# A change to a kernel

A Trainium2 kernel in raw Bass. Each change is traced through the code before it is run; then its result is given, and at the end why.

## The inputs

From the reference program:

~~~python
D_MODEL = 1024
BATCH = 1
SEQ = 512
DEPTH = 2
GRID_W = 64
CTX_LEN = 256
HEAD_DIM = 64
D_CONV = 512
CONV_K = 31
NA_HEADS = 8
NA_MAX_ROWS = 8
NA_COLS = 16
WA_HEADS = 8
WA_KV_HEADS = 2
WA_WINDOW = 128
WA_BLOCK = 128
ROPE_BASE = 10000.0
EPS = 1e-6
D_NA = NA_HEADS * HEAD_DIM
D_WA = WA_HEADS * HEAD_DIM
D_WA_KV = WA_KV_HEADS * HEAD_DIM
SPLIT_SIZES = (2 * D_CONV, D_CONV, D_NA, D_NA, D_NA, D_NA, D_WA, D_WA_KV, D_WA_KV, D_WA, 3 * D_MODEL)
D_IN = sum(SPLIT_SIZES)
SPLIT_POINTS = tuple(int(v) for v in np.cumsum(SPLIT_SIZES)[:-1])
SPLIT_STARTS = (0,) + SPLIT_POINTS
N_MIXERS = 2
LRU_WIDTH = 1280
LRU_BLOCKS = 10
LRU_BLOCK_W = LRU_WIDTH // LRU_BLOCKS
LRU_CONV = 4
LRU_C = 8.0
N_HEADS = 16
N_KV = 4
GROUP = N_HEADS // N_KV
N_BRANCH = 3
CMP_BLOCK = 32
CMP_STRIDE = 16
CMP_HIDDEN = 256
SEL_BLOCK = 64
N_SELECT = 8
WINDOW = 512
Q_BLOCK = 64
FORCED_BONUS = 1e4
NEG = -1e30
Q_COLS = N_HEADS * HEAD_DIM
KV_COLS = 2 * N_KV * HEAD_DIM
D_FF = 3072
FFN_CONV = 3
def setup_inputs(seed=0):
    out = dict(first_inputs(seed))
    for name, value in second_inputs(seed + 1).items():
        if name != "x":
            out[name + "_2"] = value
    return out
def setup_inputs(seed=0):
    import zlib
    import numpy as np
    out = dict(_drawn_inputs(seed))
    spreads = {}
    factors = {'norm_g': 8.0,
     'b_ada': 3.615,
     'conv_b': 8.0,
     'cln_g': 8.0,
     'cln_b': 8.0,
     'na_q_norm': 8.0,
     'na_k_norm': 8.0,
     'na_rpb': 8.0,
     'wa_q_norm': 8.0,
     'wa_k_norm': 8.0,
     'wa_sink': 8.0,
     'lru_gate_b_2': 180.096,
     'nsa_cmp_b1_2': 64.0,
     'ffn_conv_b_2': 30.648,
     'lru_norm_g_2': 64.0,
     'lru_conv_b_2': 64.0,
     'lru_gate_w_2': 47.424,
     'lru_a_param_2': 62.04,
     'nsa_norm_g_2': 8.0,
     'nsa_w_in_2': 3.337,
     'nsa_cmp_pos_2': 8.0,
     'nsa_cmp_w1_2': 5.437,
     'nsa_cmp_w2_2': 4.496,
     'nsa_w_out_2': 3.132,
     'ffn_norm_g_2': 8.0,
     'lru_w_in_2': 8.0,
     'lru_conv_w_2': 8.0,
     'lru_w_out_2': 8.0}
    for name, (base, spread) in spreads.items():
        noise = np.random.default_rng([zlib.crc32(name.encode()), seed]).standard_normal(out[name].shape)
        drawn = base * np.exp(spread * noise) if base else spread * noise
        out[name] = jnp.asarray(drawn.astype(out[name].dtype))
    for name, factor in factors.items():
        out[name] = (out[name] * factor).astype(out[name].dtype)
    return out
~~~

## The kernel

This version passes the check below. Parts that the changes do not touch are left out, as marked.

~~~python
import itertools
import math
from contextlib import ExitStack
import numpy as np
import concourse.bass as bass
from concourse import mybir
F32 = mybir.dt.float32
F32R = mybir.dt.float32r
ALU = mybir.AluOpType
ACT = mybir.ActivationFunctionType
AX = mybir.AxisListType
S = 512
# ... lines 13 to 36 left out
def listed(keys):
    out = []
    for k in keys:
        if isinstance(k, list):
            out += listed(k)
        elif k is not None:
            out.append(k)
    return out
class Events:
    def __init__(self, make):
        self.make, self.sems, self.known = make, {}, None
        self.begin()
    def begin(self):
        self.count, self.latest, self.at, self.seen = {}, {}, {}, {}
    def again(self):
        self.known = self.at
        self.begin()
# ... lines 54 to 57 left out
    def did(self, name, *keys, by=1):
        n = self.count[name] = self.count.get(name, 0) + by
        self.latest[name.split("_")[0]] = (name, n)
        for k in keys:
            self.at.setdefault(k, []).append((name, n))
        return self.sem(name), by
    def here(self, who, key):
        if who in self.latest:
            self.at.setdefault(key, []).append(self.latest[who])
    def due(self, who, *keys):
        need, seen = {}, self.seen.setdefault(who, {})
        for k in listed(keys):
            for name, n in (self.known[k] if self.known is not None else ()):
                if n > seen.get(name, 0):
                    need[name] = seen[name] = n
        return [(self.sem(name), n) for name, n in sorted(need.items())]
class Ring:
# ... lines 75 to 77 left out
        self.slot, self.after = {}, {}
    def take(self, name):
        i = self.idle.pop(0)
        self.slot[name], self.after[name] = i, self.free[i]
    def release(self, name, *keys):
        i = self.slot[name]
        assert i not in self.idle
        self.idle.append(i)
# ... lines 86 to 88 left out
    def lend(self, which):
        assert all(i in self.idle for i in which)
# ... lines 91 to 98 left out
        self.banks, self.free, self.held, self.after = banks, free, {}, {}
    def take(self, name, which):
        self.held[name] = which
        self.after[name] = listed([self.free[i] for i in which])
# ... lines 103 to 109 left out
class Inert:
# ... lines 111 to 115 left out
    def preload_act_table_set(self, *a): return self
# ... lines 117 to 126 left out
def in_turn(tasks):
    under_way = []
    for g in tasks:
        next(g)
        under_way = [a for a in under_way if next(a, "end") != "end"] + [g]
    while under_way:
        under_way = [a for a in under_way if next(a, "end") != "end"]
R768 = [(0, 512, 0), (512, 256, 512)]
R512 = [(0, 512, 0)]
NTK, RX = (NT, S), (R768, R512)
# ... lines 137 to 142 left out
def window(br, t):
    if t >= 4:
        return []
    if br:
        lo, hi = max(t - 1, 0), min(t + 2, 4)
        return [(128 * lo, 128 * (hi - lo), 128)]
    return [(384, 128, 0), (0, 128, 128)] if t == 3 else [(128 * t, 256, 0)]
TAPS = ((124, 6), (62, 3))
# ... lines 151 to 165 left out
KEEP = {
    ('vt', ('av', 0, 0, 0)): 7,
    ('max', 0, 0, 0, 0, 3): 9,
    ('st', 0, 0, 0, 0, 3): 3,
    ('vt', ('av', 0, 0, 2)): 7,
    ('lin', ('cg', 0, 0, 0), 0, 'w_in0', 8, 8): 10,
    ('max', 0, 1, 0, 0, 2): 4,
    ('max', 0, 1, 2, 0, 0): 4,
    ('max', 0, 1, 3, 0, 0): 4,
# ... lines 175 to 183 stand in the diff
}
# ... lines 185 to 191 stand in the diff
class Plan:
    def __init__(self, PS, STAT, T, U):
        self.pairs, self.stat = Ring(PS), Ring(STAT)
        self.tmp = self.T_ring = Ring(T)
        self.W, self.wj, self.parts = [], {}, {}
        self.steps, self.sub = {}, {}
        self.orders, self.banks, self.pts = {}, {}, {}
        self.begin()
        for L in range(2):
# ... lines 201 to 206 left out
    def chunk(self, name, part, args):
        self.wj[name, part] = len(self.W)
        self.W.append(args)
    def linear(self, name, parts):
        self.pairs.take(name)
        self.parts[name] = parts
        for i, (args, _) in enumerate(parts):
# ... lines 214 to 248 left out
    def begin(self):
# ... lines 250 to 296 left out
            self.pairs.release(("ca", L, m), ("glu", L, m))
            self.tmp.release(("csg", L, m), ("glu", L, m))
            if (L, m) == (1, 2):
                for x in ("y", "v", "a"):
                    self.tmp.release((BORDER, x), ("hlc", 7))
    def branch(self, L, br):
        cq, ck, cv, cg = (3584, 4096, 4224, 4352) if br else (1536, 2048, 2560, 3072)
        cm = 4864 + 1024 * (1 + br)
# ... lines 305 to 310 stand in the diff
            nm = (kind, L, br, m)
            if kind == "av":
                return {8: [("vev", nm)], 10: [("vt", nm)], 12: [("vout", nm)]} if br else {8: [("vev", nm)]}
            if kind == "ag":
# ... lines 315 to 320 stand in the diff
            if L and br and kind == "aq" and m:
                return {8: [("nrm1", nm)], 12: [("nrm2", nm)], 14: [("nrm3", nm)], 18: [("rot", nm)], 20: [("rot2", nm)]}
            if br:
                c[15] = [("rot", nm)]
                c[16] = [("rot2", nm)]
            return c
        def tops(p, f):
            return [("max", L, br, p, f, j) for j in range(len(maxima(L, br)))]
        def rows(p, f):
            return [("tr", L, br, p, f, half) for half in range(2 if L == 0 else 1)]
        def used(p, f, among, after, pin):
            out = []
            for i in range(nst + 1):
                if i < nst:
                    out.append(("st", L, br, p, f, i))
                if i == 1 and br:
                    out.append(("es", L, br, p, f))
                if i == 1:
                    out.append(None)
                if i:
                    out.append(("pv", L, br, p, f, i - 1))
                if i == after and among:
                    out.append(pin)
                if i >= after:
                    out += among[i - after:i - after + 1]
            return out + among[nst + 1 - after:] + ([("sink", L, br, p, f)] if br else []) + [("fin", L, br, p, f)]
        def heads(p):
            if p < 0:
# ... lines 349 to 355 stand in the diff
            units = sum(isinstance(u, tuple) for u in extra)
            hold = sum(u is None for u in extra)
            held = min(1.0, 0.6 * (last - first) / max(hold, 1))
            when, t, n = {}, first, len(steps)
            for i, u in enumerate(extra):
                if u is None:
                    t, hold = t + held, hold - 1
                elif isinstance(u, int):
                    t = max(t, u)
                else:
                    t, units = t + max(0.0, last - t - held * hold) / units, units - 1
                    when.setdefault(min(n, int(t + 0.5)), []).append(u)
            out = []
            for i in range(n):
                out += [steps[i]] + at.pop(i + 1, []) + when.pop(i + 1, [])
            assert not when
            return out, {k - n: v for k, v in at.items()}
        def tapped(units, every, late=False):
            out, n = [], -every if late else 0
            for u in units:
                out.append(u)
                if u[0] == "lin" and not br:
                    n += 1
                    if n > 0 and int(n / every) > int((n - 1) / every) and taps:
                        out.append(taps.pop())
            return out
        taps = [("taps", L)] * (TAPS[L][0] - 2 * (3 - L) * TAPS[L][1])
        order, late = [], {}
        for ph in range(5):
            if ph == 0:
                chunks = [("ak", 0, ck), ("aq", 0, cq), ("av", 0, cv)] + ([] if br else [("ak", 1, ck)])
# ... lines 387 to 397 stand in the diff
                    at.setdefault(len(steps) + k, []).extend(v)
                steps += lin(kind, m, col) if kind != "cm" else conv_mixed(m)
            n = len(steps)
            if ph == 0:
                at.setdefault(12 if br else 1, []).insert(0, ("set", L, br))
            if ph and not br:
                at.setdefault(1, []).append(("vt", ("av", L, br, ph - 1)))
                at.setdefault(1, []).append(("vout", ("av", L, br, ph - 1)))
            for f in range(2):
                to = [("out", (kind, L, br, q), f) for kind in ("ak", "aq") for q in [ph - f if ph > 1 else ph] if q < 4 and (kind == "aq" or not br or q == 0)]
# ... lines 408 to 414 stand in the diff
        if L == 0 and br:
            order[4:4] = [("modend", L, 2)]
        order += [("split", ("ag", L, br, m)) for m in range(4)]
        spots = iter(range(-2, 30))
        def beside(steps):
            out, half_ = list(steps), len(steps) // 2
            if L == 0 and not br and (i := next(spots)) >= 0:
                out[half_:half_] = tick(i)
# ... lines 423 to 428 stand in the diff
            nm = ("pj", L, br, m)
            return [("lin", nm, k, f"w_proj_{'c' if br else 'b'}{L}", m, 4) for k in range(4)] + [("pjev", nm)]
        if br:
            for m in range(1 if L else 4, 5):
                order += merge(m)
            for m in range(8):
                order += proj(m) + (merge(m + 5) if m < 3 else [])
                order += [("yhl", L, k) for k in range(2 * m - 8, 2 * m - 6) if k >= 0]
# ... lines 437 to 443 stand in the diff
        for m in range(4):
# ... lines 445 to 452 stand in the diff
                order += beside([("lin", nm, k, f"w_proj_a{L}", m - 1, 4) for k in range(4)] + [("paev", nm)])
        return order + (tick(30) + tick(31) if L == 0 else [])
    def attn(self, L, br):
        order = self.orders[L, br] = self.branch(L, br)
        for i in (2, 3):
            assert i in self.pairs.idle
        lent = self.pairs.lend([2, 3])
# ... lines 460 to 464 left out
        for u in order:
            kind, nm = u[0], u[1]
            if kind == "lin":
                if u[2] == 0:
                    woven = nm[0] in ("ak", "aq", "av", "ag") or nm[0] == "mg" and nm[3] < 3 and not br
# ... lines 470 to 498 left out
            elif kind in ("gev", "mgev"):
                tmp.take((nm, "g"))
                pairs.release(nm, (nm, "g"))
            elif kind == "pjev":
                pairs.release(nm, ("yp",) + nm[1:] if br else ("y", L, 0, nm[3]))
                tmp.release((("mg",) + nm[1:], "g"), ("y", L, 2 * br, nm[3]))
            elif kind == "paev":
                pairs.release(nm, ("yc",) + nm[1:])
                tmp.release((("cm",) + nm[1:], "g"), ("y", L, 1, nm[3]))
            elif kind == "cgev":
# ... lines 509 to 515 left out
            elif kind == "ln0":
                tmp.take(("csq", L, 0))
            elif kind == "ln1":
# ... lines 519 to 524 left out
            elif kind == "lnv":
                pairs.take(("var", L))
            elif kind == "ln2":
                self.rsqrt(("ln", L), ("var", L))
            elif kind == "ln3":
# ... lines 530 to 544 left out
            elif kind == "pv":
# ... lines 546 to 548 left out
                pt.release(("st",) + u[1:], ("pv",) + u[1:])
            elif kind == "fin":
                B.release(("o",) + u[1:], ("fin",) + u[1:])
            elif kind == "gate":
                if u[4] == 1:
                    tmp.release((("ag", L, br, u[3]), "g"), ("gated", L, br, u[3], 0), ("gated", L, br, u[3], 1))
# ... lines 555 to 578 left out
    def ffn(self, i, sq):
        self.root_held(sq)
        for m in range(24):
            a, b = ("fa", i, m), ("fb", i, m)
            self.linear(a, [((f"ffn_in{i}", m, 0, 1024, 1), list(range(8)))])
            self.tmp.take((a, "pa"))
            self.pairs.release(a, (a, "pa"))
            self.tmp.take((a, "u"))
            self.tmp.release((a, "pa"), (a, "conv"))
# ... lines 588 to 591 left out
    def recur(self, m):
        nm = ("rx", m)
        self.linear(nm, [(("lru_in", 10 + m, 0, 1024, 1), list(range(8)))])
        self.tmp.take((nm, "pa"))
        self.pairs.release(nm, (nm, "pa"))
        self.tmp.take((nm, "xc"))
        self.tmp.release((nm, "pa"), (nm, "xc"))
# ... lines 599 to 605 left out
        nm = ("ry", m)
# ... lines 607 to 635 left out
    def unit(self, *u):
# ... lines 637 to 687 left out
        elif u[0] == "sum":
# ... lines 689 to 697 left out
        elif u[0] == "pv":
# ... lines 699 to 703 left out
    def most(self, n):
        for _ in range(n):
            i = self.nmax
            if i > 0:
                self.unit("sum", i - 1)
# ... lines 709 to 719 left out
    def nsa_projections(self):
        at = {(2, 4): [("const",)], (5, 3): [("gt", ("n", 20))], (5, 5): [("gl", 0)], (5, 7): [("gl", 1)], (6, 1): [("gl", 2)], (6, 3): [("gl", 3)],
              (12, 4): [("hid", 0)], (13, 0): [("c2", 0)], (13, 4): [("c2out", 0)], (16, 2): [("hid", 1)], (16, 6): [("c2", 1)], (17, 0): [("c2out", 1)]}
        for kv, i in ((0, 9), (1, 12)):
            for j in range(4):
                at.setdefault((i, 1 + 2 * j), []).append(("rr", kv, j))
        for kv, where in enumerate((((10, 2), (10, 6), (11, 2), (11, 6)), ((13, 2), (14, 2), (15, 2), (15, 6)))):
            for i, w in enumerate(where):
                at.setdefault(w, []).append(("w1", kv, i // 2, i % 2))
        for qt in range(4):
            for step, u in ((6, ("c1", qt, 0)), (7, ("c1", qt, 1)), (7, ("cadd", qt, 0)), (8, ("cadd", qt, 1)), (9, ("cexp", qt)), (14, ("ct", qt)), (15, ("cpt", qt))):
                at.setdefault((16 + qt + step // 8, step % 8), []).append(u)
        turns = [0, 1, 12, 16, 20, 2, 3, 8, 9, 4, 10, 11, 5, 13, 6, 7, 17, 14, 15, 18, 19]
        for i, m in enumerate(turns):
            if m in VALUES:
                at.setdefault((i + 1, 3), []).append(("vt", ("n", m)))
                at.setdefault((i + 1, 5), []).append(("vout", ("n", m)))
            elif m < 8 or m in KEYS:
                for f in range(2):
                    at.setdefault((i + 1, f), []).append(("high", m, f))
                    at.setdefault((i + 1, 1 + 2 * f), []).append(("low", m, f))
        share = 0.0
        for i, m in enumerate(turns):
            for k in range(8):
# ... lines 744 to 748 left out
                for u in at.pop((i, k), []):
# ... lines 750 to 764 left out
    def nsa_scores(self):
        parts = [(g, qt, b, kt) for g in range(4) for qt in range(4) for b in range(2) for kt in range(qt + 1)]
        share, n = 0.0, len(parts)
        for i in range(n + 2):
# ... lines 769 to 784 left out
            if i % 2:
                for g, qt, b, kt in parts[max(i - 3, 0):i - 1]:
                    self.unit("pv", g, qt, b, kt)
                    if b == 0 and kt == 0:
                        self.unit("cv", g, qt)
                    if b == 1 and kt == qt:
                        self.unit("ev", g, qt)
def build(nc, t, out):
# ... lines 793 to 795 left out
    with ctx:
        X = sb("X", [128, 8, S])
        RAW = [sb(f"RAW{i}", [128, 1024]) for i in range(NRAW)]
        WH = [sb(f"WH{i}", [128, 1024], F32R) for i in range(NSPL)]
        WL = [sb(f"WL{i}", [128, 1024], F32R) for i in range(NSPL)]
# ... lines 801 to 818 left out
        HH, HL, Y, CC, CSG, APD, CGH, CGL = ([None, None] for _ in range(8))
        OO, QA, QB, KA, KB, VV, QG, PT, AGH, AGL = ({} for _ in range(10))
        MKR, IDR, RC, ER, BS, BT = ([None, None] for _ in range(6))
        for L in range(2):
            with ExitStack() as lay:
                ntk = NTK[L]
                HH[L] = sb(f"Hh{L}", [128, 8, NT], F32R, lay)
                HL[L] = sb(f"Hl{L}", [128, 8, NT], F32R, lay)
                def placed(at, *shapes):
                    with ExitStack() as ph:
                        if at:
                            sb(f"gap{L}{at}{shapes[0][0]}", [128, at], F32, ph)
                        return [sb(f"{name}{L}", shape, dt, ph) for name, shape, dt in shapes]
# ... lines 832 to 838 stand in the diff
                def shared(br):
                    return [(f"V{br}", [128, 6, 192], F32), (f"Pa{br}", [128, 512], F32), (f"Pb{br}", [128, 512], F32)]
                def set_of(br, a, b):
                    QA[L, br], QB[L, br], KA[L, br], KB[L, br] = a
                    VV[L, br], pa, pb = b
                    PT[L, br] = [pa, pb]
                OO[L, 0], = placed(n4, ("O0", [128, 4, ntk], F32))
                AGH[L, 0], AGL[L, 0] = placed(2 * n4, ("Gh0", [128, 4, ntk], F32R), ("Gl0", [128, 4, ntk], F32R))
                pad = NT + 45 if L == 0 else S + 30
                got = placed(2 * n4, *operands(0), *shared(0), ("QG0", [128, 1], F32), ("BS", [128, 4, 256], F32), ("BT", [128, 1024], F32), *[(f"AP{i}", [128, pad], F32) for i in range(4)])
                set_of(0, got[0:4], got[4:7])
                QG[L, 0], BS[L], BT[L], APD[L] = got[7], got[8], got[9], got[10:14]
                OO[L, 1], = placed(0, ("O1", [128, 4, ntk], F32))
                AGH[L, 1], AGL[L, 1] = placed(n4, ("Gh1", [128, 4, ntk], F32R), ("Gl1", [128, 4, ntk], F32R))
                more = [("ID", [128, 128], F32R), ("MK", [128, 256], F32R), ("Ea", [128, 512], F32)]
                rest = [("RC", [128, 1024], F32), ("QG1", [128, 1], F32), ("Eb", [128, 256], F32)]
                if L == 0:
                    got = placed(n4, *operands(1), *shared(1), *more) + placed(6 * n4, *rest)
                else:
                    v, pa, pb = shared(1)
                    low = placed(n4, v, pa, *more[0:2])
                    high = placed(6 * n4, *operands(1), pb, more[2], *rest)
# ... lines 861 to 891 left out
        with ExitStack() as ph:
# ... lines 893 to 900 left out
            NMX, SUM, LSU, RUP, GLC, GLM, GLE = (sb(x, [128, w], F32, ph) for x, w in (("NMX", 128), ("SUM", 128), ("LSU", 128), ("RUP", 128), ("GLC", 128), ("GLM", 192), ("GLE", 192)))
# ... lines 902 to 919 left out
        did, due, here = E.did, E.due, E.here
# ... lines 921 to 935 left out
        rounded = [j for j, w in enumerate(P.W) if w[4]]
        half = {j: i % NSPL for i, j in enumerate(rounded)}
        earlier = {j: ("wfree", rounded[i - NSPL]) if i >= NSPL else None for i, j in enumerate(rounded)}
# ... lines 939 to 983 left out
        def pe_linear(pe, name, rhs, ranges, need, among=None):
            ps = pairs.of(name)
            parts = P.parts[name]
            total, seen = sum(len(ks) for _, ks in parts), 0
            for part, (_, ks) in enumerate(parts):
                j = P.wj[name, part]
                hi, lo = WH[half[j]], WL[half[j]]
                for w in due("pe", ("wlo", j), pairs.after[name]):
                    pe.wait_ge(*w)
                for i, k in enumerate(ks):
# ... lines 994 to 996 left out
                    for a, n, c in ranges:
                        for q, (wt, x) in enumerate(((hi, xh), (hi, xl), (lo, xh))):
# ... lines 999 to 1058 left out
        def dve_rms(dve, sq, hh, hl, need, scale_of, bias_of, split=None):
            begin = sq == "in"
            ri = buf("ri0") if begin else buf((BORDER, "y"))
            ranges = R768 if begin else R512
            def low(k):
                h = buf(("h", sq, k))
                for q, (a0, n, c) in enumerate(ranges):
                    bi, lo, hi = bias_of(k, q), hl[:, k, a0:a0 + n], hh[:, k, a0:a0 + n].bitcast(F32)
                    for w in due("dve", ("hh", sq, k, q)):
                        dve.wait_ge(*w)
                    if bi is None:
                        dve.tensor_tensor(lo, h[:, a0:a0 + n], hi, ALU.subtract).then_inc(*did("dve_h", ("hl", sq, k)))
                    else:
                        dve.scalar_tensor_tensor(lo, h[:, a0:a0 + n], bi, hi, ALU.add, ALU.subtract).then_inc(*did("dve_h", ("hl", sq, k)))
# ... lines 1073 to 1189 left out
        def pe_first(pe):
            for k in range(8):
                for kind in ("cb", "ca"):
                    name = (kind, 0, 0)
                    ps, j = pairs.of(name), P.wj[name, 0]
                    hi, lo = WH[half[j]], WL[half[j]]
# ... lines 1196 to 1471 left out
        def act_ln(act, L, u):
            ntk = NTK[L]
            for m in range(4) if u[0] in ("ln1", "ln3") else ():
                if u[0] == "ln1":
                    for w in due("act", ("cenm", L, m), was(("csq", L, m))):
                        act.wait_ge(*w)
                    act.activation(buf(("csq", L, m))[:, 0:ntk], CC[L][:, m, :], ACT.Square).then_inc(*did("act_csq", ("csq", L, m)))
# ... lines 1479 to 1484 left out
            if u[0] == "ln4":
# ... lines 1486 to 1488 left out
                act.activation(CGH[L][:, m, :], CSG[L][:, m, :], ACT.Copy).then_inc(*did("act_g", ("cgh", L, m)))
        def dve_ln(dve, L, u):
            ntk = NTK[L]
# ... lines 1492 to 1498 left out
            if u[0] == "ln1":
                for m in range(4):
                    for w in due("dve", ("mean", L)):
                        dve.wait_ge(*w)
                    dve.scalar_tensor_tensor(CC[L][:, m, :], pairs.of(("mean", L))[:, 0:ntk], -1.0 / 512, CC[L][:, m, :], ALU.mult, ALU.add).then_inc(*did("dve_cen", ("cenm", L, m), ("cen", L)))
                for m in range(1, 4):
                    for w in due("dve", ("csq", L, m), ("csa", L, m - 1) if m > 1 else ("csq", L, 0)):
                        dve.wait_ge(*w)
                    dve.tensor_tensor(sums, sums, buf(("csq", L, m))[:, 0:ntk], ALU.add).then_inc(*did("dve_cen", ("csa", L, m)))
            if u[0] == "ln3":
                for m in range(4):
                    for w in due("dve", (("ln", L), "done")):
                        dve.wait_ge(*w)
                    dve.tensor_tensor(CC[L][:, m, :], CC[L][:, m, :], buf((("ln", L), "y"))[:, 0:ntk], ALU.mult).then_inc(*did("dve_ln", ("lny", L, m)))
            if u[0] == "ln2":
                dve_rsqrt(dve, ("ln", L), pairs.of(("var", L)), ntk, 1.0 / 512, ("csm", L))
            if u[0] == "ln4":
# ... lines 1516 to 1518 left out
                dve.tensor_tensor(CSG[L][:, m, :], CSG[L][:, m, :], CC[L][:, m, :], ALU.mult).then_inc(*did("dve_g", ("cgm", L, m)))
                for w in due("dve", ("cgh", L, m)):
                    dve.wait_ge(*w)
                dve.tensor_tensor(CGL[L][:, m, :], CSG[L][:, m, :], CGH[L][:, m, :].bitcast(F32), ALU.subtract).then_inc(*did("dve_g", ("cgl", L, m), *([("attn", L, 1)] if m == 3 else [])))
# ... lines 1523 to 1557 left out
        def pe_step(pe, L, u):
            nm, k, n = u[1], u[2], u[5]
            ps, j = pairs.of(nm), P.wj[nm, 0]
            hi, lo = WH[half[j]], WL[half[j]]
# ... lines 1562 to 1566 left out
            else:
                xh, xl, need = *hsrc(L)(k), [hneed(L)(k), ("hlc", k) if L and nm[0] in ("ak", "av") else None]
# ... lines 1569 to 1576 left out
            for a, w_, c in ranges_of(L, nm[0]):
                for q, (wt, x) in enumerate(((hi, xh), (hi, xl), (lo, xh))):
# ... lines 1579 to 1581 left out
        def pe_attn(pe, L, br):
            here("pe", ("attn", L, br))
            B = P.banks[L, br]
            for u in P.orders[L, br]:
# ... lines 1586 to 1598 left out
                elif u[0] == "pv":
# ... lines 1600 to 1602 left out
                elif u[0] in ("ln1", "lnv"):
# ... lines 1604 to 1608 left out
                elif u == ("split", ("ag", L, br, 0)):
                    here("pe", ("attnout", L, br))
        def pe_norm(pe, L, br, u):
            nm = u[1]
            if u[0] == "nrm2":
# ... lines 1614 to 1618 left out
                mm.then_inc(*did("pe_nrm", (nm, "sum")))
# ... lines 1620 to 1653 left out
        def pe_rows(pe, L, br, u, B):
# ... lines 1655 to 1658 left out
            for i, t_ in enumerate(tiles):
# ... lines 1660 to 1682 left out
        def pe_mix_values(pe, L, br, u, B):
# ... lines 1684 to 1687 left out
            for i, (key, q0, n, c) in enumerate(parts[k]):
                b, g = key // 128, slot(br, p, f)
                for w in due("pe", ("ex",) + u[1:], (("av", L, br, 0 if br else p), "out"), ("vone", L, br), B.after["o", L, br, p, f] if k == 0 else None):
# ... lines 1691 to 1694 left out
                end = (i == 1 if ctx_q else k == last and i == len(parts[k]) - 1) and not br
                mm = pe.matmul(dst, VV[L, br][:, b, 64 * g:64 * g + 128], src, start=first, stop=end)
            mm.then_inc(*did("pe_pv", ("pv",) + u[1:]))
        def pe_sink(pe, L, br, u):
            p, f = u[3:]
            pick = CO[:, 192:320] if slot(br, p, f) else CO[:, 256:384]
            for half, (a0, n, c) in enumerate(RX[L]):
# ... lines 1702 to 1714 left out
        def act_attn(act, L, br):
            ntk = NTK[L]
            here("act", ("attn", L, br))
            B = P.banks[L, br]
            tail = [("mg", L, br, m) for m in range(0 if L and br else 3 + br, 8)] + [("cm", L, br, m) for m in range(8)]
            act.preload_act_table_set("natural_log_exp_and_others")
            for u in P.orders[L, br]:
# ... lines 1722 to 1726 left out
                    act_set(act, L, br)
                elif u[0] in ("nrm1", "nrm2"):
                    act_norm(act, L, br, u)
                elif u[0] in ("ln1", "ln2", "ln3", "ln4"):
                    act_ln(act, L, u)
                elif u[0] == "tick":
                    act_split(act, ahead(("mod",) + u[1:]))
# ... lines 1734 to 1742 stand in the diff
                        act.wait_ge(*w)
                    act.activation(HH[L][:, k, 0:ntk], Y[L][:, k, :], ACT.Copy).then_inc(*did("act_yh", ("yh", L, k)))
                elif u[0] == "out":
                    act_out(act, L, br, nm, u[2])
                elif u[0] == "vev":
                    for dst, src in moved(br, "av", buf((nm, "v")), pairs.of(nm), NT):
                        for w in due("act", ("lin", nm), was((nm, "v"))):
                            act.wait_ge(*w)
                        act.activation(dst, src, ACT.Copy).then_inc(*did("act_v", (nm, "v")))
                elif u[0] in ("gev", "mgev"):
                    for w in due("act", ("lin", nm), was((nm, "g"))):
                        act.wait_ge(*w)
                    act.activation(buf((nm, "g"))[:, 0:ntk], pairs.of(nm)[:, 0:ntk], ACT.Silu if u[0] == "gev" else ACT.Sigmoid).then_inc(*did("act_gate", (nm, "g")))
                    if nm not in tail:
                        act.preload_act_table_set("natural_log_exp_and_others")
# ... lines 1758 to 1763 left out
                elif u[0] == "st":
                    p, f, k = u[3:]
                    n = sum(x[2] for x in score_parts(L, br)[k])
# ... lines 1767 to 1784 left out
        def act_norm(act, L, br, u):
# ... lines 1786 to 1793 left out
            for i, h in enumerate((slice(0, n // 2), slice(n // 2, n))):
                for w in due("act", (nm, "sum"), was((nm, "y")), ("eps",)):
                    act.wait_ge(*w)
                act.activation(y[:, h], ps[:, h], ACT.Ln, bias=EPSC[:, 0:1], scale=1.0 / 64).then_inc(*did("act_rs", (nm, "ln", i)))
            for i, h in enumerate((slice(0, n // 2), slice(n // 2, n))):
# ... lines 1799 to 1801 left out
        def act_out(act, L, br, nm, f):
# ... lines 1803 to 1805 left out
            if kind == "ak":
                to = [(KA[L, br][0:64, 0, 0:n], 0, "h0"), (KA[L, br][64:128, 0, 0:n], 0, "d0")] if f == 0 else [(KA[L, br][0:64, 1, 0:n], 64, "h1")]
            else:
                to = [(QA[L, br][0:64, 0, 0:n], 0, "h0")] if f == 0 else [(QA[L, br][0:64, 1, 0:n], 64, "h1"), (QB[L, br][0:64, 1, 0:n], 64, "d1")]
            if L and br:
                if kind == "ak":
                    to = to if f == 0 else [(KA[L, br][64:128, 1, 0:n], 64, "p1")] + to
                else:
                    to = to + [(QB[L, br][0:64, 0, 0:n], 0, "p0")] if f == 0 else [(QB[L, br][64:128, 1, 0:n], 64, "p1")] + to
            for dst, at, key in to:
# ... lines 1816 to 1818 left out
        def act_rows(act, L, br, u, B):
# ... lines 1820 to 1822 left out
            for w in due("act", ("rowt",) + u[1:], (("aq", L, br, p), "out", f)):
                act.wait_ge(*w)
            act.activation(row, B.of(u)[0:1, 0:n], ACT.Copy, scale=-1.0).then_inc(*did("act_row", ("row",) + u[1:]))
        def act_sink(act, L, br, u):
            p, f = u[3:]
            before = ("sk", L, br, p, 0) if f else ("sk", L, br, p - 1, 1) if p else ("ez", L)
            for half, (a0, n, c) in enumerate(RX[L]):
# ... lines 1830 to 1837 left out
        def act_fin(act, L, br, u):
            p, f = u[3:]
            den, r = sums(L, br, u)
            last = ("sk", L, br, p, f) if br else ("pv", L, br, p, f, len(score_parts(L, br)) - 1)
# ... lines 1842 to 1847 left out
        def dve_attn(dve, L, br, tg):
            ntk = NTK[L]
# ... lines 1850 to 1852 left out
            for u in P.orders[L, br]:
# ... lines 1854 to 1866 left out
                elif u[0] == "taps":
                    next(tg)
                elif u[0] in ("ln0", "ln1", "ln2", "ln3", "ln4"):
# ... lines 1870 to 1895 left out
                elif u[0] == "split":
# ... lines 1897 to 1899 left out
                    for (dst, src), (hi, _) in zip(gated(L, br, AGL[L, br][:, m, :], OO[L, br][:, m, :]), gated(L, br, AGH[L, br][:, m, :].bitcast(F32), OO[L, br][:, m, :])):
                        for w in due("dve", (nm, "hi"), ("gated", L, br, m, 0), ("gated", L, br, m, 1), ("attnout", L, br)):
                            dve.wait_ge(*w)
                        dve.tensor_tensor(dst, src, hi, ALU.subtract).then_inc(*did("dve_g", (nm, "lo")))
                elif u[0] == "pjev" and not br:
                    m = nm[3]
                    for w in due("dve", ("lin", nm), (("mg",) + nm[1:], "g"), ("attnout", L, br), [("tap", 0, i, 30) for i in range(m - 4)] if L == 0 else None):
                        dve.wait_ge(*w)
                    dve.tensor_tensor(Y[L][:, m, :], buf((("mg",) + nm[1:], "g"))[:, 0:ntk], pairs.of(nm)[:, 0:ntk], ALU.mult).then_inc(*did("dve_y", ("y", L, 0, m)))
                elif u[0] in ("pjev", "paev"):
                    m, by, key = nm[3], ("cm" if u[0] == "paev" else "mg",) + nm[1:], "yc" if u[0] == "paev" else "yp"
# ... lines 1911 to 1913 left out
                    dve.tensor_tensor(sg, sg, pairs.of(nm)[:, 0:ntk], ALU.mult).then_inc(*did("dve_y", (key,) + nm[1:]))
# ... lines 1915 to 1917 left out
                elif u[0] == "yhl":
# ... lines 1919 to 1921 left out
                    dve.tensor_tensor(HL[L][:, k, 0:ntk], Y[L][:, k, :], HH[L][:, k, 0:ntk].bitcast(F32), ALU.subtract).then_inc(*did("dve_yl", ("yl", L, k)))
# ... lines 1923 to 1998 left out
        def pool_attn(pool, L, br):
            ntk = NTK[L]
# ... lines 2001 to 2010 left out
            for u in P.orders[L, br]:
# ... lines 2012 to 2015 left out
                elif u[0] == "out" and not (L and br):
# ... lines 2017 to 2019 left out
                    if kind == "ak":
                        to = [(KA[L, br][64:128, 1, 0:n], 64, "p1")] if f else []
                    else:
                        to = [(QB[L, br][64:128, 1, 0:n], 64, "p1")] if f else [(QB[L, br][0:64, 0, 0:n], 0, "p0")]
# ... lines 2024 to 2213 left out
        def dve_ffn(dve, i):
            sq = FFN_IN[i]
            cw, cb = SM_AT[f"ffn_cw{i}"][0], SM_AT[f"ffn_cb{i}"][0]
            for m in range(24):
                a, b = ("fa", i, m), ("fb", i, m)
                pa, u = buf((a, "pa")), buf((a, "u"))[:, 0:S]
# ... lines 2220 to 2224 left out
                dve.memset(pa[:, 0:2], 0.0).then_inc(*did("dve_z", (a, "z")))
                for w in due("dve", ("lin", a), (("root", sq), "done"), was((a, "pa"))):
                    dve.wait_ge(*w)
                dve.tensor_tensor(pa[:, 2:2 + S], pairs.of(a)[:, 0:S], RI[:, :], ALU.mult).then_inc(*did("dve_pa", (a, "pa")))
                for w in due("dve", (a, "pa"), (a, "z"), was((a, "u"))):
                    dve.wait_ge(*w)
                dve.tensor_scalar(u, pa[:, 0:S], smc(cw + 3 * m, cw + 3 * m + 1), smc(cb + m, cb + m + 1), ALU.mult, ALU.add).then_inc(*did("dve_c", (a, "c", 0)))
                for k in (1, 2):
                    for w in due("dve", (a, "c", k - 1)):
                        dve.wait_ge(*w)
                    dve.scalar_tensor_tensor(u, pa[:, k:k + S], smc(cw + 3 * m + k, cw + 3 * m + k + 1), u, ALU.mult, ALU.add).then_inc(*did("dve_c", (a, "c", k) if k == 1 else (a, "conv")))
# ... lines 2236 to 2335 left out
        def dve_lru(dve):
            for turn in range(12):
# ... lines 2338 to 2344 left out
                if turn < 10:
# ... lines 2346 to 2348 left out
                    dve.tensor_tensor(XS[turn % 3][:, 1, :], buf((nm, "xc"))[:, 0:S], XS[turn % 3][:, 0, :].bitcast(F32), ALU.subtract).then_inc(*did("dve_xs", (nm, "lo")))
# ... lines 2350 to 2378 left out
        def dve_taken(dve, m):
            nm, cw = ("rx", m), SM_AT["lru_conv_w"][0]
            pa, xc = buf((nm, "pa")), buf((nm, "xc"))[:, 0:S]
            for w in due("dve", was((nm, "pa"))):
                dve.wait_ge(*w)
            dve.memset(pa[:, 0:3], 0.0).then_inc(*did("dve_z", (nm, "z")))
            for w in due("dve", ("lin", nm), (("root", LHN), "done"), was((nm, "pa"))):
                dve.wait_ge(*w)
            dve.tensor_tensor(pa[:, 3:3 + S], pairs.of(nm)[:, 0:S], RI[:, :], ALU.mult).then_inc(*did("dve_pa", (nm, "pa")))
            for w in due("dve", (nm, "pa"), (nm, "z"), was((nm, "xc")), ("sm2",)):
                dve.wait_ge(*w)
            dve.tensor_scalar(xc, pa[:, 0:S], smc(cw + 4 * m, cw + 4 * m + 1), sm("lru_conv_b", m, 1), ALU.mult, ALU.add).then_inc(*did("dve_c", (nm, "c", 0)))
            for k in (1, 2, 3):
                for w in due("dve", (nm, "c", k - 1)):
                    dve.wait_ge(*w)
                dve.scalar_tensor_tensor(xc, pa[:, k:k + S], smc(cw + 4 * m + k, cw + 4 * m + k + 1), xc, ALU.mult, ALU.add).then_inc(*did("dve_c", *([(nm, "c", k)] if k < 3 else [(nm, "xc_"), (nm, "xc")])))
# ... lines 2395 to 2439 left out
        def pool_nsa(pool):
# ... lines 2441 to 2449 left out
            for u in P.norder:
# ... lines 2451 to 2474 left out
                elif u[0] == "q2":
                    g = u[1]
                    to = Q2[g % 2]
# ... lines 2478 to 2481 left out
                    pool.tensor_copy(to[0:64, :, :], NQ[0:64, 4 * g:4 * g + 4, :].bitcast(F32)).then_inc(*did("pool_q", ("q2", g), ("pool", "n", turn)))
# ... lines 2483 to 2485 left out
                    pool.tensor_copy(to[64:128, :, :].rearrange("p h (t q) -> p h t q", t=4), QCO[64:128, 4 * g:4 * g + 4, :].unsqueeze(3).broadcast_to([64, 4, 4, 128])).then_inc(*did("pool_q", ("q2c", g), ("pool", "n", turn)))
# ... lines 2487 to 2801 left out
        def dve_nsa_gates(dve, i):
# ... lines 2803 to 2815 left out
            elif i == 3:
                for b in range(2):
                    to = GLC[:, :].rearrange("p (g t b h) -> p b t g h", g=4, t=4, b=2)[:, b, :, :, :]
# ... lines 2819 to 2821 left out
                    dve.tensor_tensor(to, lm[:, :, 16 + 16 * b:32 + 16 * b].rearrange("p t (g h) -> p t g h", g=4), less, ALU.subtract).then_inc(*did("dve_gl", ("glc",)))
# ... lines 2823 to 2833 left out
        def dve_compressed(dve, u):
# ... lines 2835 to 2863 left out
            dve.scalar_tensor_tensor(sv[:, 48:64], sv[:, 32:48], RV[:, qt:qt + 1], GT0[:, 16 * qt:16 * qt + 16], ALU.mult, ALU.mult).then_inc(*did("dve_cs", ("cg", qt)))
# ... lines 2865 to 2905 left out
        def act_end(act):
            for w in due("act", ("end", 0)):
                act.wait_ge(*w)
            act.activation(ROOT, FULL, ACT.Ln).then_inc(*did("act_rs", ("end", 1)))
            for w in due("act", ("end", 1)):
                act.wait_ge(*w)
            act.activation(ROOT, ROOT, ACT.Exp, scale=-0.5).then_inc(*did("act_rs", ("end", 2)))
# ... lines 2913 to 2916 left out
        def dve_end(dve):
            for w in due("dve", ("sqm", LAST, 7)):
                dve.wait_ge(*w)
            dve.tensor_scalar(FULL, pairs.of(("sq", LAST))[:, 0:4], 1.0 / 1024, EPS, ALU.mult, ALU.add).then_inc(*did("dve_rs", ("end", 0)))
# ... lines 2921 to 2923 left out
            dve.scalar_tensor_tensor(HALF, ROOT, -0.5, ROOT, ALU.mult, ALU.mult).then_inc(*did("dve_rs", ("end", 3)))
            for w in due("dve", ("end", 3)):
                dve.wait_ge(*w)
            dve.tensor_tensor(HALF, HALF, FULL, ALU.mult).then_inc(*did("dve_rs", ("end", 4)))
            for w in due("dve", ("end", 4)):
                dve.wait_ge(*w)
            dve.scalar_tensor_tensor(ROOT, HALF, 1.5, ROOT, ALU.add, ALU.mult).then_inc(*did("dve_rs", ("end", 5)))
# ... lines 2931 to 2986 left out
        done.update(act=0, dve=0, pool=0, sync=0, turn=0)
# ... lines 2988 to 3135 left out
~~~

## The check

Each version is built for the chip and then run in the instruction-level simulator with its race detector on. The run must end, and the outputs must be finite and agree with the reference within bounds. A version can fail by a data race, a semaphore race, a deadlock, NaN or inf, wrong values, a read of memory that it has not written, or a refusal by the build. The simulator fills memory that was never written with NaN and refuses most reads of bytes that still belong to an earlier tile. The race detector takes semaphore waits and drains, with what follows from them, as order. Queue order serves between TensorE's matmuls and transposes, except in the row-tile case below; on another engine it does not order a compute instruction's write after an earlier compute instruction's read, whatever the distance. It also counts as data races, when nothing orders them, two engines on one PSUM bank and 32-partition quadrant, reads included; two matmuls from different row tiles of one tiling mode into one bank and quadrant; and two Pool instructions in which different Q7 cores both read or both write the same 16 partitions, the cores being counted from each operand's start partition. A wait on an engine's compute instruction covers its earlier compute instructions. Most reads of SBUF or PSUM bytes last written under another tensor's name are refused, padding included.

## Change 1, to the kernel above

~~~diff
--- before.py
+++ after.py
@@ -175,9 +175,6 @@
     ('pv', 0, 1, 3, 0, 0): 4,
     ('vt', ('av', 1, 0, 0)): 5,
     ('max', 1, 0, 0, 0, 3): 7,
-    ('pv', 1, 0, 0, 1, 3): 4,
-    ('max', 1, 0, 2, 0, 3): 2,
-    ('pv', 1, 0, 3, 0, 3): 4,
     ('rot', ('ak', 1, 1, 0)): 5,
     ('max', 1, 1, 0, 0, 0): 2,
     ('max', 1, 1, 0, 0, 2): 3,
@@ -185,7 +182,6 @@
 KEEP_OWN = {
     ('pj', 0, 0, 0): 7,
     ('pj', 1, 0, 0): 7,
-    ('mg', 1, 0, 7): 5,
 }
 LAST = ("f", 1)
 BORDER = ("root", ("o", 0))
@@ -305,6 +301,8 @@
         nt, nst = (6 if L == 0 else 4), len(score_parts(L, br))
         def lin(kind, m, col):
             return [("lin", (kind, L, br, m), k, f"w_in{L}", (col + 128 * m) // 128, 8) for k in range(8)]
+        def gates(ph):
+            return [("cg", ph - 1, 1024)] if L else []
         def conv_mixed(m):
             return [("lin", ("cm", L, 0, m), k, f"w_in{L}", (4864 + 128 * m) // 128, 8) for k in range(8)] + [("lin", ("pa", L, 0, m), k, f"w_proj_a{L}", m, 4) for k in range(4)]
         def chain(kind, m):
@@ -315,6 +313,8 @@
                 return {8: [("gev", nm)]}
             if kind == "mg":
                 return {8: [("mgev", nm)]}
+            if kind == "cg":
+                return {8: [("cgev", nm)]}
             if kind == "cm":
                 return {8: [("mgev", (kind, L, 0, m))], 12: [("paev", ("pa", L, 0, m))]}
             c = {8: [("nrm1", nm)], 11: [("nrm2", nm)], 13 if br else 14: [("nrm3", nm)]}
@@ -349,7 +349,7 @@
                 return []
             a, b = [None] * HOLDS[L][0], [None] * HOLDS[L][1]
             start = [5] + tops(0, 0) + a + rows(0, 0) + b[1:] if p == 0 else [1 if br else 3]
-            ready = (25 if L else 19) if br else 22
+            ready = (25 if L else 19) if br else 27 if L else 22
             later = tops(p + 1, 0) if p < 3 else []
             return start + used(p, 0, tops(p, 1), 1, 0) + a + rows(p, 1) + b[1:] + used(p, 1, later, 3, ready) + (a + rows(p + 1, 0) + b[1:] if later else [])
         def woven(steps, at, first, last, extra):
@@ -387,11 +387,11 @@
             elif ph < 4 and br:
                 chunks = [("aq", ph, cq), ("ag", ph - 1, cg)] + ([("cm", 2 * ph, 4864), ("cm", 2 * ph + 1, 4864)] if L else [("mg", ph - 1, cm)])
             elif ph < 4:
-                chunks = [("aq", ph, cq), ("ag", ph - 1, cg), ("av", ph, cv), ("ak", ph + 1, ck) if ph < 3 else ("mg", 0, cm)]
+                chunks = [("aq", ph, cq), ("ag", ph - 1, cg)] + gates(ph) + [("av", ph, cv), ("ak", ph + 1, ck) if ph < 3 else ("mg", 0, cm)]
             elif br:
                 chunks = [("ag", 3, cg), ("mg", 0 if L else 3, cm)]
             else:
-                chunks = [("ag", 3, cg), ("mg", 1, cm), ("mg", 2, cm)]
+                chunks = [("ag", 3, cg)] + gates(ph) + [("mg", 1, cm), ("mg", 2, cm)]
             steps, at = [], {k: list(v) for k, v in late.items()}
             for kind, m, col in chunks:
                 for k, v in chain(kind, m).items():
@@ -408,7 +408,7 @@
                 if ph == 0:
                     at.setdefault(n if br else n - 8, []).extend(to)
                 elif to and (ph > 1 or f == 0):
-                    at.setdefault(1 if f else 22 if L and br else 18, []).extend(to)
+                    at.setdefault(1 if f else 22 if L else 18, []).extend(to)
             made, late = woven(steps, at, 0, n, heads(ph - 1))
             order += tapped(made, 3 if L == 0 else 5, ph > 0) + ([("gate", L, br, ph - 1, f) for f in range(2)] if ph else [])
         assert not late
@@ -423,6 +423,22 @@
             return out
         def tick(i):
             return ([("modend", L, i // 8 - 2)] if i % 8 == 1 and i > 8 else []) + [("tick", i // 8 - 1, i % 8)]
+        def normed(units):
+            steps = {0: [("ln0", L)], 4: [("ln1", L)], 10: [("lnv", L)], 14: [("ln2", L)], 20: [("ln3", L)]}
+            begin = max(i for i, u in enumerate(units) if u[0] == "taps")
+            end = sum(u[0] == "lin" for u in units[begin:])
+            assert end > 20
+            steps.update({end + 1: [("ln4", L, 0), ("ln4", L, 1)], end + 3: [("ln4", L, 2)], end + 5: [("ln4", L, 3)]})
+            for m in range(2):
+                units = units + conv_mixed(m)[0:8] + [("mgev", ("cm", L, 0, m))] + conv_mixed(m)[8:] + [("paev", ("pa", L, 0, m))]
+            out, n = [], 0
+            for i, u in enumerate(units):
+                out.append(u)
+                if i >= begin:
+                    n += i > begin and u[0] == "lin"
+                    out += steps.pop(n, [])
+            assert not steps
+            return out
         def merge(m):
             return lin("mg", m, cm) + [("mgev", ("mg", L, br, m))]
         def proj(m):
@@ -437,7 +453,10 @@
             return order
         tail = merge(3)
         for m in range(8):
-            tail += beside(proj(m)) + (beside(merge(m + 4)) if m < 4 else [])
+            ahead_ = m + 3 if L and 1 <= m < 5 else m + 4 if m < 4 and not L else None
+            tail += beside(proj(m)) + (beside(merge(ahead_)) if ahead_ else [])
+        if L:
+            return order + normed(tapped(tail, 1.8) + taps)
         order += tapped(tail, 1.8) + taps
         conv = [[("ln1", L)], [("lnv", L)], [("ln2", L)], [("ln3", L), ("ln4", L, 0), ("ln4", L, 1), ("ln4", L, 2)]]
         order += [("ln0", L)]
@@ -445,8 +464,8 @@
             steps, at = lin("cg", m, 1024), ((3, 8, 4, 4) if L == 0 else (3, 7, 3, 3))[m]
             order += beside(steps[0:at] + conv[m] + steps[at:] + [("cgev", ("cg", L, br, m))])
         order += [("ln4", L, 3)]
-        for m in range(3 if L else 9):
-            if m < (2 if L else 8):
+        for m in range(9):
+            if m < 8:
                 order += beside(lin("cm", m, 4864) + [("mgev", ("cm", L, br, m))])
             if m:
                 nm = ("pa", L, br, m - 1)
@@ -832,7 +851,7 @@
                 n4 = 4 * ntk
                 CC[L], = placed(0, ("C", [128, 4, ntk], F32))
                 Y[L], = placed(4 * n4, ("Y", [128, 8, ntk], F32))
-                CSG[L], = placed(n4, ("SG", [128, 4, ntk], F32))
+                CSG[L], = placed(15680 if L else n4, ("SG", [128, 4, ntk], F32))
                 CGH[L], CGL[L] = placed(2 * n4, ("CGh", [128, 4, ntk], F32R), ("CGl", [128, 4, ntk], F32R))
                 def operands(br):
                     return [(f"QA{br}", [128, 2, ntk], F32R), (f"QB{br}", [128, 2, ntk], F32R), (f"KA{br}", [128, 2, NT], F32R), (f"KB{br}", [128, 2, NT], F32R)]
@@ -1734,9 +1753,11 @@
                     if u[2] == 7:
                         act_mod_end(act, u[1])
                 elif u[0] == "cgev":
-                    for w in due("act", ("lin", nm), [(("ag", L, br, m), "lo") for m in range(4)]):
+                    for w in due("act", ("lin", nm), [(("ag", L, br, m), "lo") for m in range(4)] if L == 0 else None):
                         act.wait_ge(*w)
                     act.activation(CSG[L][:, nm[3], :], pairs.of(nm)[:, 0:ntk], ACT.Silu).then_inc(*did("act_gate", ("cgs", L, nm[3])))
+                    if L:
+                        act.preload_act_table_set("natural_log_exp_and_others")
                 elif u[0] == "yhl":
                     k = u[2]
                     for w in due("act", ("y", L, 2, k), ("lin", ("mg", L, br, 7))):
~~~

### Trace

1. The diff in order:
   - `KEEP` loses three L=1 entries and `KEEP_OWN` loses `mg 1,0,7`. `KEEP` is keyed by units, `KEEP_OWN` by names.
   - `gates(ph)` yields one `cg` chunk for L=1, and `chain` gains a `cgev` at offset 8.
   - `ready` becomes 27 for L=1 branch 0.
   - `gates` enters phases 1 to 4 of branch 0.
   - The `out` units of f=0 move from step 18 to step 22 for L=1.
   - `normed` places ln0 to ln4 among the tail linears and appends `conv_mixed(0)` and `conv_mixed(1)`.
   - The tail for L=1 uses `ahead_`, so merges shift by one.
   - The conv loop `range(9)` now serves only L=0.
   - `CSG[1]` moves from element n4 to 15680.
   - `cgev` drops the `ag lo` wait for L=1 and preloads a table set.

2. Does `CSG[1]` at 15680 land on a live tile of branch 0? For L=1, ntk is 512 and n4 is 2048.
   - The branch 0 group starts at 4096. Operands take 1024+1024+1536+1536 = 5120, to 9216. V takes 1152, to 10368. Pa and Pb run to 11392.
   - QG0 padded to 128 bytes runs to 11424, BS to 12448 and BT to 13472. Four pads of 542 (544 padded) reach 15648, below 15680.
   - CC is 0..2048, O0 2048..4096, Gh0/Gl0 4096..8192 and Y 8192..12288.
   - CSG is 15680..17728, so it is disjoint from all of these during branch 0.

3. Is the dropped wait `[(("ag", L, br, m), "lo") ...]` still needed for L=1? At n4 the old CSG shared 2048..4096 with O0, which the split reads. The new place does not touch O0, so nothing in that wait guards CSG now. The layer 0 tenant at that address is `Y[0]`, 12288..18432. It is read by `yhl`, whose halves feed the layer's output matmuls, and the layer 1 input follows from those. `cgev` waits on `("lin", nm)`, which comes after that chain.

4. Branch 1 of L=1 puts its high group at 12288: QA to 13312, QB to 14336, KA to 15872, KB to 17408, Pb to 17920. CSG overlaps the end of KA1, all of KB1 and part of Pb1. Its last reader is DVE, the `CGL[L]` subtract, which at m == 3 records `("attn", L, 1)`. That is the key for branch 1's start. Which branch 1 writers wait on it is left out. The key already covered AP bytes under QA1 and QB1. Ea starts at 17920, beyond CSG's end, so constants loaded early are not hit. The extent does not grow past branch 1's own.

5. Does `max(... "taps")` leave more than 20 linears? For L=1, taps = 62 - 2·2·3 = 50.
   - Phase 0 has 32 linears and gives 6 taps.
   - Phases 1 to 3 have 40 each with n starting at -5, giving 7 each.
   - Phase 4 has 32 and gives 5. The sum is 32, which leaves 18.
   - The tail has 8 + 32 + 32 = 72 linears. At 1.8 per tap the 18th falls after linear 33 (33/1.8 = 18.33, 32/1.8 = 17.78). None is left over.
   - end = 72 - 33 = 39, so the assert holds.

6. The placement of the norm: ln0 right after the last tap, ln1 after linear 37, lnv 43, ln2 47, ln3 53. ln4 comes at n = 40, 42 and 44, inside the eight `cm` linears of `conv_mixed(0)` (n = 40 to 47). The `pa` linears begin at n = 48, after `ln4 3`. Every step is popped, so `assert not steps` holds.

7. CGH/CGL cover 4096..8192, the same bytes as Gh0/Gl0, which the `proj` matmuls read. Formerly `cg` linears came after all projections, so `cgev` also covered those reads. Now they come earlier. What keeps the CGH write behind the last `proj(7)` read?
   - `pjev 7` on DVE waits `("lin", nm)` for pj 7, and it precedes every ln4 in the order.
   - DVE then writes CSG by `did("dve_g", ("cgm", L, m))`. ScalarE copies CSG into CGH. Its wait lies in left-out lines, but the copy consumes that product, so `cgm` is among its keys.
   - A wait on an engine's compute instruction covers its earlier compute instructions, so the chain is pj 7 matmul, pjev 7, cgm, cgh. The CGL write follows cgh on DVE. The lost order is replaced.

8. The split's reads and writes of AGH/AGL sit before pjev on DVE, and the Trainium skill's PSUM page says matmuls start and complete in program order, so the pj 7 wait covers all earlier projection reads.

9. Merges: `ahead_` gives m=1→4, 2→5, 3→6, 4→7. `proj(4)` uses mg 4, merged after `proj(1)`; `proj(7)` uses mg 7, merged after `proj(4)`. Each gate exists before its `pjev`.

10. Temporaries: at ln1 the live gates are mg 3, 4, 5 with `csq` 0 and one more `csq` tile at a time. After linear 40 mg 3 is freed, and mg 4 goes at 52. The old tail already held several gates. The size of `T` is left out, so an exhausted `idle` cannot be formed.

11. Pairs: `cg` is one more chunk in the same pattern, taken at its first linear and released at `cgev` eight steps later. The plan's `woven` test does not list `cg`; what follows it is left out. Branch 1 of the passing order already runs unlisted `cm` and `mg` linears inside its attention phases, so an unlisted name does not by itself end the loan of pairs 2 and 3. A branch 0 condition could still differ.

12. `ready` 27 and `out` at 22: in phase 1 aq runs steps 0 to 7, nrm3 stands at 14, and out at 22 follows it. Phase 4 has n = 32 and no f=0 output, so 27 < 32. The pin moves only later than its producer.

13. Table loads: `cgev` uses Silu, and then the log/exp set is preloaded, as for `gev`. The skill's ScalarE page says the back end puts a load before every activation that needs one, so a set switch costs time, not values.

14. Could engines wait in a cycle? All engines walk one order. ln0 (DVE) precedes the mean matmul in ln1, which precedes the centring and squares, and lnv precedes ln2. `cg` linears need only h, weights and a free pair. No backward dependence appears.

15. Weighing: the riskiest new access is ScalarE's CGH write over Gh0 while projections may still read it. The DVE sequence `pjev 7` then `cgm` closes it. The second is CSG over KB1, closed by `("attn", L, 1)`. What remains uncertain is the ring capacities and the lines after `woven`. No printed line leads to a failure, so the forecast is a pass.

Verdict before the run: it passes the check (chance of passing: 69 in 100).

### Result

The version passed the check. It also gave the right result on a Trainium2 chip.

## Why change 1 passed

A near version read memory that it had not written, or went out of bounds:

~~~text
RuntimeError: Attempt to read data for sbuf tensor AP31 (id: 135) accessed memory that's potentially conflicting with
  - SG1 (line 811, 
~~~

From that version to this one:

~~~diff
--- before.py
+++ after.py
@@ -425,6 +425,9 @@
             return ([("modend", L, i // 8 - 2)] if i % 8 == 1 and i > 8 else []) + [("tick", i // 8 - 1, i % 8)]
         def normed(units):
-            steps = {0: [("ln0", L)], 4: [("ln1", L)], 10: [("lnv", L)], 14: [("ln2", L)], 22: [("ln3", L)] + [("ln4", L, m) for m in range(3)], 28: [("ln4", L, 3)]}
+            steps = {0: [("ln0", L)], 4: [("ln1", L)], 10: [("lnv", L)], 14: [("ln2", L)], 20: [("ln3", L)]}
             begin = max(i for i, u in enumerate(units) if u[0] == "taps")
+            end = sum(u[0] == "lin" for u in units[begin:])
+            assert end > 20
+            steps.update({end + 1: [("ln4", L, 0), ("ln4", L, 1)], end + 3: [("ln4", L, 2)], end + 5: [("ln4", L, 3)]})
             for m in range(2):
                 units = units + conv_mixed(m)[0:8] + [("mgev", ("cm", L, 0, m))] + conv_mixed(m)[8:] + [("paev", ("pa", L, 0, m))]
@@ -849,5 +852,5 @@
                 CC[L], = placed(0, ("C", [128, 4, ntk], F32))
                 Y[L], = placed(4 * n4, ("Y", [128, 8, ntk], F32))
-                CSG[L], = placed(15616 if L else n4, ("SG", [128, 4, ntk], F32))
+                CSG[L], = placed(15680 if L else n4, ("SG", [128, 4, ntk], F32))
                 CGH[L], CGL[L] = placed(2 * n4, ("CGh", [128, 4, ntk], F32R), ("CGl", [128, 4, ntk], F32R))
                 def operands(br):
~~~

The easiest place to break was the new address of `CSG[1]`. `cgev` now runs in phases 1 to 4, while `taps` units, which work on the `AP` pads, continue into the tail. Here `15680 if L else n4` keeps CSG clear of the last pad.

In elements, branch 0 starts at 4096. Operands, V, Pa and Pb end at 11392. QG0, BS, BT and four pads of 542 follow. The alignment is not printed: 32-byte padding ends the pads at 15624 and 128-byte padding at 15648, both below 15680.

The near version placed `SG` at 15616. With either padding the data of the last pad ends past that, at 15622 or 15646. A packing without padding, ending at 15609, would have fitted. Its message names exactly this pair, `AP31` (pad 3 of layer 1) read over `SG1`. The likely writer is the `cgev` of m = 0, whose block starts at the CSG base. The deciding rule comes from the check and the message: most reads of bytes last written under another tensor's name are refused.

CGH over Gh0 is kept by `pjev` 7 standing before `cgm` on DVE.

The trace in hindsight. The forecast was right. Step 2 decided it by adding up the pads and comparing with 15680; its "QG0 padded to 128 bytes" is a guess, but 32 bytes also fits.

Step 3 is false in "The layer 0 tenant at that address is Y[0]": layer 0's BT (ending near 16520) and its pads, which follow, also lie there; `Y[0]` is the later one.

Step 4 is false in "covered AP bytes under QA1 and QB1": QA1 is 12288 to 13312 and the pads start at 13448 or later, so they lie under QB1 and KA1; BS and BT lie under QA1.

Steps 4, 7, 10 and 11 rested on left-out lines: branch 1's waits, the CGH wait, the size of `T`, and the loan of pairs. The pass settles these for the simulator.

To carry over. When a hand-placed buffer moves so that its writer can run beside another phase, add up that phase's tensors with their padding and compare the last byte with the new base. Padding of 13 or 37 elements in all decided the near version here.
